# A change to a kernel

A Trainium2 kernel in raw Bass. Each change is traced through the code before it is run; then its result is given, and at the end why.

## The inputs

From the reference program:

~~~python
D_MODEL = 1024
BATCH = 1
SEQ = 256
DEPTH = 2
N_MEM = 256
D_FF = 2816
EPS = 1e-6
GLA_HEADS = 4
GLA_DK = D_MODEL // 2 // GLA_HEADS
GLA_DV = D_MODEL // GLA_HEADS
GLA_GATE_RANK = 16
GLA_GATE_TAU = 16.0
GLA_CHUNK = 64
MLA_HEADS = 8
MLA_Q_RANK = 384
MLA_KV_RANK = 256
MLA_NOPE = 128
MLA_ROPE = 64
MLA_DV = 128
ROPE_BASE = 10000.0
Q_BLOCK = 128
MEM_HEADS = 4
MEM_DH = 128
MEM_Q_WIDTH = MEM_HEADS * MEM_DH
MIX_WIDTH = D_MODEL + MEM_Q_WIDTH
GLA_WIDTHS = (GLA_HEADS * GLA_DK, GLA_HEADS * GLA_DK, GLA_HEADS * GLA_DV,
              GLA_GATE_RANK, GLA_HEADS * GLA_DV, MEM_Q_WIDTH)
GLA_IN = sum(GLA_WIDTHS)
GLA_SPLITS = tuple(int(c) for c in np.cumsum(GLA_WIDTHS)[:-1])
MLA_WIDTHS = (MLA_Q_RANK, MLA_KV_RANK, MLA_ROPE, MEM_Q_WIDTH)
MLA_IN = sum(MLA_WIDTHS)
MLA_SPLITS = tuple(int(c) for c in np.cumsum(MLA_WIDTHS)[:-1])
N_GLA = (DEPTH + 1) // 2
N_MLA = DEPTH // 2
RET_HEADS = 4
RET_QK_DIM = 128
RET_V_DIM = 256
MLSTM_HEADS = 4
MLSTM_QK_DIM = 128
def setup_inputs(seed=0):
    out = dict(first_inputs(seed))
    for name, value in second_inputs(seed + 1).items():
        if name != "x":
            out[name + "_2"] = value
    return out
def setup_inputs(seed=0):
    import zlib
    import numpy as np
    out = dict(_drawn_inputs(seed))
    spreads = {}
    factors = {'ffn1_norm': 3.849,
     'ffn2_norm': 5.106,
     'mix_norm': 2.693,
     'mem_norm': 8.0,
     'memq_norm': 8.0,
     'memk_norm': 8.0,
     'gla_b_alpha': 2.801,
     'gla_out_norm': 5.767,
     'mla_q_norm': 8.0,
     'mla_kv_norm': 8.0,
     'mla_qn_norm': 8.0,
     'mla_qr_norm': 8.0,
     'mla_kn_norm': 8.0,
     'mla_kr_norm': 8.0,
     'b_merge_2': 8.0,
     'conv_b_2': 8.0,
     'ret_norm_g_2': 26.29,
     'mlstm_norm_g_2': 190.991}
    for name, (base, spread) in spreads.items():
        noise = np.random.default_rng([zlib.crc32(name.encode()), seed]).standard_normal(out[name].shape)
        drawn = base * np.exp(spread * noise) if base else spread * noise
        out[name] = __import__('jax').numpy.asarray(drawn.astype(out[name].dtype))
    for name, factor in factors.items():
        out[name] = (out[name] * factor).astype(out[name].dtype)
    return out
~~~

## The kernel

This version passes the check below. Parts that the changes do not touch are left out, as marked.

~~~python
from contextlib import ExitStack
import numpy as np
import concourse.bass as bass
from concourse import mybir
F32 = mybir.dt.float32
F32R = mybir.dt.float32r
BF16 = mybir.dt.bfloat16
U32 = mybir.dt.uint32
ACT = mybir.ActivationFunctionType
ALU = mybir.AluOpType
AX_X = mybir.AxisListType.X
P = 128
T = 256
D = 1024
DT = D // P
# ... lines 16 to 19 left out
HEADS = 4
# ... lines 21 to 43 left out
B2 = _n[0]
B2_IN, B2_RET, B2_ML, B2_OUT, B2_FFN = (
    _take(n) for n in (IN2_SLOTS, PROJ_SLOTS, PROJ_SLOTS, PROJ_SLOTS, FFN_SLOTS))
LAYER2_SLOTS = _n[0] - B2
SLOTS = B2 + LAYERS * LAYER2_SLOTS
AHEAD = 2
assert SLOTS % RING == 0 and LAYER2_SLOTS % RING == 0 and B2 % RING == 0
PARAMS = {}
for _name, _w in (("ffn1_norm0", 8), ("ffn1_norm1", 8), ("ffn2_norm0", 8), ("ffn2_norm1", 8), ("mix_norm0", 8),
# ... lines 53 to 55 left out
    PARAMS[_name] = (sum(w for _, w in PARAMS.values()), _w)
NPARAM = sum(w for _, w in PARAMS.values())
PARAMS2 = {}
for _name, _w in (("b_merge", 16), ("conv_w", 32), ("conv_b", 8), ("ret_g", 8), ("ml_g", 8), ("ln1_g", 8),
                  ("ln1_b", 8), ("ln2_g", 8), ("ln2_b", 8), ("b_if", 1)):
    PARAMS2[_name] = (sum(w for _, w in PARAMS2.values()), _w)
NPARAM2 = sum(w for _, w in PARAMS2.values())
CONSTS = {}
for _group in ((("ones", 128), ("ident", 128)),
# ... lines 65 to 67 left out
    _at = 0 if "ones" in dict(_group) else NCOMMON
# ... lines 69 to 71 left out
    if "ones" in dict(_group):
        NCOMMON = _at
NCONST = max(o + w for o, w in CONSTS.values())
# ... lines 75 to 78 left out
def build(nc, d_slots, d_x, d_mem, d_params, d_params2, d_consts, d_out):
    with ExitStack() as ctx:
        def sb(name, shape, dt=F32):
            return ctx.enter_context(nc.sbuf_tensor(name, shape, dt))
        def sem(name):
            return ctx.enter_context(nc.semaphore(name))
# ... lines 85 to 106 left out
        def par2(name, i=0):
            o, _ = PARAMS2[name]
            return lp[:, o + i:o + i + 1]
# ... lines 110 to 130 left out
        ones, ones_half, ident = const("ones"), const("ones_half"), const("ident")
        acc = banks(0, 4, DT, T)
        gate_ps, up_ps = banks(4, 1, 512), banks(5, 1, 512)
        loaded = sem("loaded")
        raw_full = [sem(f"raw_full{j}") for j in range(RING)]
        hi_ready, lo_ready, slot_used = sem("hi_ready"), sem("lo_ready"), sem("slot_used")
        consts_set = sem("consts_set")
        evicted = sem("evicted")
        ffn_gate, ffn_silu, ffn_scaled = sem("ffn_gate"), sem("ffn_silu"), sem("ffn_scaled")
        ffn_mul, ffn_hh, ffn_hl = sem("ffn_mul"), sem("ffn_hh"), sem("ffn_hl")
        fin_hi, fin_lo, fin_step, fin_sq = sem("fin_hi"), sem("fin_lo"), sem("fin_step"), sem("fin_sq")
        fin_sums, fin_log, fin_factor = sem("fin_sums"), sem("fin_log"), sem("fin_factor")
        consts_loaded, mem_loaded, consts2_loaded = sem("consts_loaded"), sem("mem_loaded"), sem("consts2_loaded")
        mem_sq_done, mem_sums_done, mem_log, mem_factor = sem("mem_sq"), sem("mem_sums"), sem("mem_log"), sem("mem_factor")
        mem_step, mix_step = sem("mem_step"), sem("mix_step")
        mix_sq = sem("mix_sq")
        mem_normed, mem_hi_ready, mem_lo_ready = sem("mem_normed"), sem("mem_hi"), sem("mem_lo")
        x_done = sem("x_done")
        rms_sq, rms_act, rms_pe, rms_dve = sem("rms_sq"), sem("rms_act"), sem("rms_pe"), sem("rms_dve")
        split_hi, split_lo = sem("split_hi"), sem("split_lo")
        gla_act, gla_dve, gla_pe, gla_norm = sem("gla_act"), sem("gla_dve"), sem("gla_pe"), sem("gla_norm")
        att_act, att_dve, att_pe = ([sem(f"att_{e}{n}") for n in range(4)] for e in ("act", "dve", "pe"))
        att_masked, mla_sq = sem("att_masked"), sem("mla_sq")
# ... lines 154 to 160 stand in the diff
        ln_hi, ln_lo, ln_out = sem("ln_hi"), sem("ln_lo"), sem("ln_out")
        stored = sem("stored")
        def act_log(act):
            act.preload_act_table_set("natural_log")
        def act_log_exp(act):
            act.preload_act_table_set("natural_log_exp_and_others")
        def act_hi(act, c, r=0):
# ... lines 168 to 176 left out
        def pe_weight(pe, out, j, o, hi, lo, start, stop, n=P):
            pe.matmul(out, whi[:, j, o:o + n], hi, start=start, stop=False, skip_group_check=True)
            pe.matmul(out, whi[:, j, o:o + n], lo, start=False, stop=False, skip_group_check=True)
            return pe.matmul(out, wlo[:, j, o:o + n], hi, start=False, stop=stop, skip_group_check=True)
# ... lines 181 to 186 left out
        def pe_pair_first(pe, out, j, at, ready):
            pe.matmul(out, zeros[:, 0:P], zeros[:, :], start=True, stop=False, skip_group_check=True)
# ... lines 189 to 204 left out
        def pe_acc_slot(pe, j, hi, lo):
            for kk in range(2):
                for m in range(DT):
                    last = pe_weight(pe, acc[:, m], j, kk * D + m * P, hi(kk), lo(kk), False, False)
            return last
        def pe_clear_acc(pe):
            for b in range(4):
                pe.matmul(ps[:, b, :], zeros[:, 0:P], zeros[:, :], start=True, stop=False, skip_group_check=True)
        def act_split(act, src, hi):
            act.activation(hi, src, ACT.Copy).then_inc(split_hi, 1)
        def dve_split(dve, n, src, hi, lo):
            dve.wait_ge(split_hi, n + 1)
            dve.tensor_tensor(lo, src, hi.bitcast(F32), ALU.subtract).then_inc(split_lo, 1)
        RA = steps("log", "factor")
        def act_rms_square(act, src, squares):
            act.activation(squares, src, ACT.Square).then_inc(rms_sq, 1)
        def act_rms_factor(act, n, sums, factor, dim, exact=False):
            act.wait_ge(rms_pe, n + 1)
            act.activation(factor, sums, ACT.Ln, scale=1.0 / dim, bias=eps[:, 0:1]).then_inc(rms_act, 1)
            if exact:
                act_log_exp(act)
            act.wait_ge(rms_act, RA("log", n))
            act.activation(factor, factor, ACT.Exp, scale=-0.5).then_inc(rms_act, 1)
        def pe_rms(pe, n, plan, mat=None, squares=None):
# ... lines 229 to 232 left out
            for out, tiles in plan:
                for i, t in enumerate(tiles):
                    last = pe.matmul(out, ones if mat is None else mat, t, start=(i == 0), stop=(i == len(tiles) - 1),
                                     skip_group_check=True)
            last.then_inc(rms_pe, 1)
        SQUARE_STEPS = 7
        def pool_squares(pool, n, ready, src, sq, step, done):
            first = n * (SQUARE_STEPS - 1)
            for i in range(4):
# ... lines 242 to 244 left out
                pool.tensor_tensor(v, w, w, ALU.mult).then_inc(step, 1)
                if i:
                    pool.wait_ge(step, first + 2 * i)
                    pool.tensor_tensor(sq[:, 0:2], sq[:, 0:2], v, ALU.add).then_inc(done if i == 3 else step, 1)
# ... lines 249 to 259 left out
        def pair(v):
            return v.rearrange("p (a b) -> p a b", a=2)
        def pe_ffn(pe, f, c, r3, parts=None, between=None):
# ... lines 263 to 271 left out
            def down(i, s, i3, hi, lo, first=False):
# ... lines 273 to 276 left out
                pe_acc_slot(pe, (c + s) % RING, lambda kk: hi[:, kk], lambda kk: lo[:, kk]).then_inc(slot_used, 1)
# ... lines 278 to 286 left out
            if parts is None:
                pe.wait_ge(consts_loaded, 32)
                pe.wait_ge(fin_sq, f + 1)
                for k in range(2):
                    last = pe.matmul(ffn_sums, ones, sq_ffn[:, k], start=(k == 0), stop=(k == 1), skip_group_check=True)
# ... lines 292 to 312 left out
        def act_ffn(act, f, c, r3, normed, after_first=None, then=None):
            fb = f * FPAIRS
            def silu(i, gate_slots, src):
                if normed:
# ... lines 317 to 322 left out
            def hidden_hi(i, used, hi):
# ... lines 324 to 326 left out
                act.activation(flat(hi), hidden, ACT.Copy).then_inc(ffn_hh, 1)
            act_hi(act, c + 2, r3)
            act_hi(act, c + 3, r3)
            if normed:
                act_log_exp(act)
                act.wait_ge(fin_sums, f + 1)
                act.activation(stat[:, :], ffn_sums, ACT.Ln, scale=1.0 / D, bias=eps[:, 0:1]).then_inc(fin_log, 1)
# ... lines 334 to 353 left out
        def dve_ffn(dve, f, c, r3, normed, before_last=None, then=None):
            fb = f * FPAIRS
            def gate(i, gate_slots, src):
                if normed:
                    dve.wait_ge(slot_used, gate_slots + c + 3 * r3)
                    dve.wait_ge(ffn_silu, fb + i)
                    dve.tensor_tensor(pair(gate_n), pair(src), bcast(stat[:, :], 2), ALU.mult).then_inc(ffn_gate, 1)
                    dve.wait_ge(ffn_silu, fb + i + 1)
                    dve.tensor_tensor(pair(silu_t), pair(silu_t), bcast(stat[:, :], 2), ALU.mult).then_inc(ffn_scaled, 1)
            def mul(i, up_slots, src=up_ps):
                dve.wait_ge(slot_used, up_slots + c + 3 * r3)
                if normed:
# ... lines 366 to 370 left out
            def hidden_lo(i, hi, lo):
                dve.wait_ge(ffn_hh, fb + i + 1)
                dve.tensor_tensor(flat(lo), hidden, flat(hi).bitcast(F32), ALU.subtract).then_inc(ffn_hl, 1)
            dve_lo(dve, c + 2, r3)
            dve_lo(dve, c + 3, r3)
            if normed:
# ... lines 377 to 398 left out
        def dve_add(dve, slots, scale, then=None):
            dve.wait_ge(slot_used, slots)
            for k in range(DT):
                dve.scalar_tensor_tensor(x[:, k], acc[:, k], scale, x[:, k], ALU.mult, ALU.add).then_inc(x_done, 1)
# ... lines 403 to 420 left out
        def pe_scores(pe, n, b, products):
            for h in range(HEADS):
                for t in range(2):
                    pairs = products(h, t)
                    for i, (q, k) in enumerate(pairs):
                        last = pe.matmul(att_tile(n, att_ps(n, b), t)[:, h], q, k[:, 0:att_keys(n, t)], start=(i == 0),
                                         stop=(i == len(pairs) - 1), skip_group_check=True)
# ... lines 428 to 445 left out
        def dve_att_max(dve, n, b, probs):
# ... lines 447 to 449 left out
            if n in ATT_MLA:
                dve.tensor_tensor(att_view(n, probs), src, bcast(const("causal"), HEADS), ALU.add).then_inc(att_masked, 1)
# ... lines 452 to 458 left out
        def act_att_exp(act, n, b, probs):
# ... lines 460 to 463 left out
            for h in range(HEADS):
                for t in range(2):
                    last = act.activation(att_tile(n, out, t)[:, h], att_tile(n, src, t)[:, h], ACT.Exp, scale=ATT_SCALE[n],
                                          bias=neg_max[:, t, h:h + 1], accum_out=row_sum[:, t, h:h + 1])
# ... lines 468 to 514 left out
        def act_mem_factor(act):
            act_log_exp(act)
            act.wait_ge(mem_sums_done, 1)
            act.activation(stat_mem[:, :], mem_sums, ACT.Ln, scale=1.0 / D, bias=eps[:, 0:1]).then_inc(mem_log, 1)
# ... lines 519 to 532 left out
        def pe_mem(pe, c, n, e):
            pe.wait_ge(mem_lo_ready, n + 1)
            for s in range(4):
                pe.wait_ge(lo_ready, c + s + 1)
                if e + s >= 3:
                    pe.wait_ge(evicted, e + s - 2)
# ... lines 539 to 542 left out
        def act_mem(act, c, n, e):
            def evict(s):
                act.wait_ge(slot_used, c + s + 1)
                src = ps[:, 4 + (e + s) % 3, :]
                if s < 2:
                    act.activation(flat(mem_k[:, 2 * s:2 * s + 2]), src, ACT.Copy).then_inc(evicted, 1)
                else:
                    act.activation(mem_v[:, :, 256 * (s - 2):256 * (s - 1)], pair(src), ACT.Copy).then_inc(evicted, 1)
# ... lines 551 to 568 left out
            act.wait_ge(evicted, e + 4)
# ... lines 570 to 599 left out
        E_MEM, E_IN, E_B2 = (0, 18), (4, 22), 27
# ... lines 601 to 625 left out
        def pe_gla(pe):
            c = L0_IN
            def run(a, b, tok=False):
                for s in range(a, b):
                    pe.wait_ge(lo_ready, c + s + 1)
                    pe.wait_ge(evicted, E_IN[0] + s - 3)
                    f = pe_pair_tok if tok else pe_pair
                    f(pe, ps[:, 4 + (E_IN[0] + s - 1) % 3, :], (c + s) % RING, MIX_AT).then_inc(slot_used, 1)
# ... lines 634 to 641 left out
            pe.wait_ge(rms_act, RA("log", RMS_MEMK[0]))
# ... lines 643 to 651 left out
            pe.wait_ge(rms_act, RA("log", RMS_MEMQ[0]))
            pe.wait_ge(gla_dve, GD("k2b"))
            for h in range(HEADS):
# ... lines 655 to 662 left out
                last = pe.matmul(ps[0:64, h, 448:512], g_k1[:, q0 + P:q0 + P + 64], qi(3), start=True, stop=True,
                                 skip_group_check=True)
# ... lines 665 to 667 left out
            pe.wait_ge(evicted, E_IN[0] + S_R - 1)
# ... lines 669 to 679 left out
            pe.wait_ge(evicted, E_MEM[1])
            pe.wait_ge(rms_dve, RMS_MEMQ[0] + 1)
            pe_scores(pe, 0, 4, lambda h, t: [(g_qm[:, h, t * P:(t + 1) * P], mem_k[:, h])])
            pe.wait_ge(rms_act, RA("log", RMS_GLA))
# ... lines 684 to 697 left out
        def act_gla(act):
# ... lines 699 to 701 left out
            def copy(s, out, func=ACT.Copy):
                act_hi(act, c + s + 2)
                used(s)
                src = ps[:, 4 + (E_IN[0] + s - 1) % 3, :]
                act.activation(out, src if len(out.shape) == 2 else pair(src), func).then_inc(evicted, 1)
# ... lines 707 to 722 left out
            act.activation(g_t0, g_t0, ACT.Ln, bias=1.0).then_inc(gla_act, 1)
# ... lines 724 to 732 left out
            act.wait_ge(evicted, E_IN[0] + S_V - 1)
# ... lines 734 to 758 left out
            act.activation(g_r[:, 6:8], pair(ps[:, 4 + (E_IN[0] + S_R + 2) % 3, :]), ACT.Silu).then_inc(evicted, 1)
# ... lines 760 to 772 left out
        def dve_gla(dve):
            def lo(s):
                dve_lo(dve, L0_IN + s + 2)
# ... lines 776 to 784 left out
            dve.wait_ge(gla_act, GA("log"))
            dve.scalar_tensor_tensor(g_z, g_z, 0.0, g_t0, ALU.min, ALU.subtract).then_inc(gla_dve, 1)
            dve.wait_ge(gla_dve, GD("min"))
            dve.tensor_tensor_scan(g_b, const("chunk_scan"), g_z, 0.0, ALU.mult, ALU.add).then_inc(gla_dve, 1)
# ... lines 789 to 793 left out
            dve.wait_ge(evicted, E_IN[0] + S_QM - 1)
# ... lines 795 to 842 left out
            for g in range(2):
# ... lines 844 to 853 left out
                dve.wait_ge(evicted, E_IN[0] + S_R + 1 + 2 * g)
# ... lines 855 to 897 left out
        def pe_mla(pe):
            c = L1_IN
            def run(a, b):
                for s in range(a, b):
                    pe.wait_ge(lo_ready, c + s + 1)
                    pe.wait_ge(evicted, E_IN[1] + s - 2)
                    pe_pair(pe, ps[:, 4 + (E_IN[1] + s) % 3, :], (c + s) % RING, MIX_AT).then_inc(slot_used, 1)
            pe.wait_ge(lo_ready, c + 1)
            pe.wait_ge(evicted, E_IN[1] - 2)
            pe_pair_first(pe, ps[:, 4 + E_IN[1] % 3, :], c % RING, MIX_AT, lambda k: pe_mix_tile(pe, 1, k)).then_inc(slot_used, 1)
            pe_head_norm(pe, RMS_MEMK[1], memk_sq)
            run(1, 4)
            pe.wait_ge(rms_sq, RMS_LAT + 1)
            for i, (k0, n, _, dim) in enumerate(LATENTS):
                for k in range(n):
                    last = pe.matmul(banks(2, 2, 4, T)[:, i], ones_half if dim == 64 else ones, m_lat_sq[:, k0 + k],
                                     start=(k == 0), stop=(k == n - 1), skip_group_check=True)
            last.then_inc(rms_pe, 1)
            run(4, 5)
            c = L1_UP
            def chunk(i):
# ... lines 919 to 921 left out
                if i < 2:
                    pe.wait_ge(evicted, E_B2)
                else:
                    pe.wait_ge(mla_dve, MD(f"copy{i - 2}"))
# ... lines 926 to 960 left out
            pe.wait_ge(rms_act, RA("log", RMS_CHUNK + 1))
# ... lines 962 to 983 left out
            pe.wait_ge(rms_act, RA("log", RMS_CHUNK + 4))
# ... lines 985 to 1003 left out
        def act_mla(act):
            c = L1_IN
            def copy(s):
                act.wait_ge(slot_used, c + s + 1)
                act.activation(flat(m_in[:, 2 * s:2 * s + 2]), ps[:, 4 + (E_IN[1] + s) % 3, :], ACT.Copy).then_inc(evicted, 1)
            act_hi(act, c + 2)
            copy(0)
            act_rms_factor(act, RMS_MEMK[1], head_sums, memk_factor, 128, exact=True)
            act_hi(act, c + 3)
            copy(1)
            act_hi(act, c + 4)
            copy(2)
            act.wait_ge(evicted, E_IN[1] + 3)
# ... lines 1017 to 1019 left out
            copy(3)
# ... lines 1021 to 1023 left out
            for i, (_, _, _, dim) in enumerate(LATENTS):
                last = act.activation(m_lat_factor[:, i], banks(2, 2, 4, T)[:, i], ACT.Ln, scale=1.0 / dim, bias=eps[:, 0:1])
            last.then_inc(rms_act, 1)
            act.wait_ge(rms_act, RA("log", n))
# ... lines 1028 to 1030 left out
            copy(4)
            act_split(act, m_lat[:, 3:5], in_hi[:, 7:9])
            act.wait_ge(evicted, E_B2)
# ... lines 1034 to 1071 left out
        def pool_mla(pool):
            for i, (v, _, _) in enumerate(CHUNKS):
                pool.wait_ge(mla_dve, MD(f"copy{i}"))
# ... lines 1075 to 1077 left out
        def dve_mla(dve):
# ... lines 1079 to 1095 left out
            dve.tensor_tensor(m_kr, m_kr, m_kr_t, ALU.add).then_inc(mla_dve, 1)
            dve_split(dve, SPLIT_LAT + 1, m_lat[:, 3:5], in_hi[:, 7:9], in_lo[:, 7:9])
            c = L1_UP
            def copy(i):
                wait_chunk(dve, i)
                dve.tensor_copy(CHUNKS[i][0], chunk_ps(i)).then_inc(mla_dve, 1)
# ... lines 1102 to 1104 left out
            copy(0)
            dve_lo(dve, c + 3)
            dve_head_norm(dve, RMS_MEMQ[1], flat(m_qm), "memq1", m_qm_factor)
            copy(1)
            dve_lo(dve, c + 4)
            norm(0)
            copy(2)
            norm(1)
            copy(3)
# ... lines 1114 to 1118 left out
            dve.tensor_tensor(m_qr, m_qr, m_qr_t, ALU.add).then_inc(mla_dve, 1)
            norm(2)
            copy(4)
# ... lines 1122 to 1141 left out
        r_qk, r_g, l_qk, l_og = view(0, 8, T), view(2048, 8, T), view(4096, 8, T), view(6144, 8, T)
        gate_a, gate_b = view(8192, 8, T), view(10240, 8, T)
        r_v, l_v = view(12288, 2, 1024), view(14336, 2, 1024)
        scores2 = view(16384, HEADS, 384)
        r_swap, c_sq = view(16384, 8, T), view(16384, 8, T)
# ... lines 1147 to 1149 left out
        ones_row = ones[0:4, 0:1].to_broadcast([4, T])
        def pe_scores2(pe, q, k):
            for h in range(HEADS):
                pe.matmul(ps[:, h, 0:P], k[:, h, P:T], q[:, h, P:T], start=True, stop=True, skip_group_check=True)
                last = pe.matmul(ps[:, h, P:384], k[:, h, 0:P], q[:, h, :], start=True, stop=True, skip_group_check=True)
            return last
        def pe_values2(pe, v):
            for h in range(HEADS):
                for d in range(2):
                    o = ps[:, h, d * T:(d + 1) * T]
                    w = slice(h * 256 + d * P, h * 256 + (d + 1) * P)
                    pe.matmul(o, v[:, 0, w], scores2[:, h, P:384], start=True, stop=False, skip_group_check=True)
                    last = pe.matmul(o[:, P:T], v[:, 1, w], scores2[:, h, 0:P], start=False, stop=True, skip_group_check=True)
            return last
        CA = steps("square", "log", "factor")
        CP = steps("mean", "var")
# ... lines 1166 to 1179 stand in the diff
                v = src[:, 2 * h:2 * h + 2]
                last = dve.scalar_tensor_tensor(v, bcast(head_mean[:, h], 2), -1.0 / 256, v, ALU.mult, ALU.add)
            last.then_inc(cen_dve, 1)
        def act_head_square(act, n, src):
            act.wait_ge(cen_dve, CD("centred", n))
            act.activation(c_sq, src, ACT.Square).then_inc(cen_act, 1)
        def act_head_factor(act, n):
            act.wait_ge(cen_pe, CP("var", n))
            act.activation(stat2[:, :], banks(2, 2, 1024), ACT.Ln, scale=1.0 / 256, bias=eps[:, 1:2]).then_inc(cen_act, 1)
            act.wait_ge(cen_act, CA("log", n))
            act.activation(stat2[:, :], stat2[:, :], ACT.Exp, scale=-0.5).then_inc(cen_act, 1)
        def dve_head_scale(dve, n, src):
            dve.wait_ge(cen_act, CA("factor", n))
            for h in range(HEADS):
                v = src[:, 2 * h:2 * h + 2]
                last = dve.tensor_tensor(v, v, bcast(stat2[:, h * T:(h + 1) * T], 2), ALU.mult)
            last.then_inc(cen_dve, 1)
        ln_mean, ln_var = banks(4, 1, T), banks(5, 1, T)
        def dve_ln_pair(dve, i, new):
            v = x[:, 2 * i:2 * i + 2]
            dve.scalar_tensor_tensor(v, v, DEEP_ALPHA, new, ALU.mult, ALU.add).then_inc(ln_x, 1)
        def pe_ln_mean(pe, n, i):
            pe.wait_ge(ln_x, 4 * n + i + 1)
            for k in (2 * i, 2 * i + 1):
                last = pe.matmul(ln_mean, ones, x[:, k], start=(k == 0), stop=(k == DT - 1), skip_group_check=True)
            if i == 3:
                last.then_inc(ln_mean_done, 1)
        def pe_ln_var(pe, n):
            for i in range(4):
                pe.wait_ge(ln_sq, 4 * n + i + 1)
                for k in (2 * i, 2 * i + 1):
                    last = pe.matmul(ln_var, ones, c_sq[:, k], start=(k == 0), stop=(k == DT - 1), skip_group_check=True)
            last.then_inc(ln_var_done, 1)
        def dve_ln_centre(dve, n):
            dve.wait_ge(ln_mean_done, n + 1)
            for i in range(4):
                v = x[:, 2 * i:2 * i + 2]
                dve.scalar_tensor_tensor(v, bcast(ln_mean, 2), -1.0 / D, v, ALU.mult, ALU.add).then_inc(ln_cen, 1)
        def act_ln_factor(act, n):
            act_log_exp(act)
            for i in range(4):
                act.wait_ge(ln_cen, 4 * n + i + 1)
                act.activation(c_sq[:, 2 * i:2 * i + 2], x[:, 2 * i:2 * i + 2], ACT.Square).then_inc(ln_sq, 1)
            act.wait_ge(ln_var_done, n + 1)
            act.activation(stat[:, :], ln_var, ACT.Ln, scale=1.0 / D, bias=eps[:, 1:2]).then_inc(ln_log, 1)
            act.wait_ge(ln_log, n + 1)
            act.activation(stat[:, :], stat[:, :], ACT.Exp, scale=-0.5).then_inc(ln_factor, 1)
        def act_ln_parts(act, n, shift):
            for k in range(DT):
                act.wait_ge(ln_z, DT * n + k + 1)
                act.activation(in_hi[:, k], x[:, k], ACT.Identity, bias=par2(shift, k)).then_inc(ln_hi, 1)
        def dve_ln_parts(dve, n, gain, shift):
            dve.wait_ge(ln_factor, n + 1)
            def lo(k):
                dve.wait_ge(ln_hi, DT * (n + 1) + k + 1)
                dve.scalar_tensor_tensor(in_lo[:, k], x[:, k], par2(shift, k), in_hi[:, k].bitcast(F32), ALU.add, ALU.subtract)\
                    .then_inc(ln_lo, 1)
            for k in range(DT):
                dve.scalar_tensor_tensor(x[:, k], x[:, k], par2(gain, k), stat[:, :], ALU.mult, ALU.mult).then_inc(ln_z, 1)
# ... lines 1239 to 1242 left out
        def pool_ln_shift(pool, n, shift):
            for k in range(DT):
                pool.wait_ge(ln_lo, DT * (n + 1) + k + 1)
                pool.tensor_scalar(x[:, k], x[:, k], par2(shift, k), None, ALU.add).then_inc(ln_out, 1)
        def ln_part(n):
            return lambda pe, k: pe.wait_ge(ln_lo, DT * n + k + 1)
        TA = steps("out")
# ... lines 1250 to 1252 left out
        r_o = view(12288, 8, T)
        LA = steps("i", "f", "abs", "exp", "log", "en", "aT", "conv0", "conv1", "conv2", "conv3", "en_b", "decays")
        LD = steps("logf", "b", "a", "m", "nm", *(f"conv{g}_{d}" for g in range(4) for d in range(4)), "x", "scores",
                   "neg_den", "denom", *(f"recip{h}" for h in range(HEADS)), "out", "gated")
        LP_ = steps("aT", "bcast", "scores", "den", "out")
        l_c, l_o = r_qk, r_g
# ... lines 1259 to 1264 left out
        S_RQK, S_GATES, S_RV, S_MQK, S_MV, S_RG, S_MO, S_GA, S_GB = 0, 4, 5, 9, 13, 17, 21, 25, 29
        def pair2(s):
            return s - (s > S_GATES)
        def bank2(s):
            return ps[:, 4 + (E_B2 + pair2(s)) % 3, :]
        def layer2_pe(pe, l):
            r3 = l * (LAYER2_SLOTS // RING)
            er = l * PAIRS2
            sp = SPLIT_B2 + l * SPLITS2
            def slot(s, tok=False, ready=None):
                pe.wait_ge(lo_ready, B2 + s + 1 + 3 * r3)
                pe.wait_ge(evicted, E_B2 + pair2(s) - 2 + er)
                j = (B2 + s) % RING
                if ready is not None:
                    last = pe_pair_first(pe, bank2(s), j, range(DT), ready)
                else:
                    last = (pe_pair_tok if tok else pe_pair)(pe, bank2(s), j)
                last.then_inc(slot_used, 1)
            def run(a, b, tok=False):
                for s in range(a, b):
                    slot(s, tok)
            n = 2 * l
            slot(S_RQK, ready=lambda k: ln_part(n)(pe, k))
            run(S_RQK + 1, S_GATES)
            pe.wait_ge(lo_ready, B2 + S_GATES + 1 + 3 * r3)
            for k in range(DT):
                last = pe_weight(pe, ps[:, 7, 0:T], (B2 + S_GATES) % RING, k * 256, in_hi[:, k], in_lo[:, k], k == 0, k == DT - 1)
            last.then_inc(slot_used, 1)
            run(S_RV, S_RV + 2, True)
            pe.wait_ge(ret_dve, TD("turned3", l))
            pe_scores2(pe, r_q, r_k).then_inc(ret_pe, 1)
            run(S_RV + 2, S_MQK, True)
            pe.wait_ge(ml_act, LA("en", l))
            for t in range(2):
                last = pe.matmul(ps[:, 7, 256 + 4 * t:260 + 4 * t], rows[0:4, ROW_A, t * P:(t + 1) * P], ident[0:4, 0:4],
                                 start=True, stop=True, skip_group_check=True)
            last.then_inc(ml_pe, 1)
            run(S_MQK, S_MQK + 1)
# ... lines 1303 to 1338 stand in the diff
                    out = ps[:, bank + i, :]
                    if i == 0:
                        last = pe_pair_first(pe, out, c % RING, at, ready)
                    else:
                        last = pe_pair(pe, out, (c + i) % RING, at)
                    last.then_inc(slot_used, 1)
                    yield i
            def parts(at):
                def ready(k):
# ... lines 1348 to 1354 stand in the diff
            for _ in proj(B2_ML, 4, ML_AT, parts({0: 4, 4: 5, 6: 6})):
                pass
            pe.wait_ge(mix_dve, XD("ret3", l))
            for i in proj(B2_OUT, 0, range(DT), parts({0: 7, 2: 8, 4: 9, 6: 10})):
                if i:
                    pe_ln_mean(pe, n, i - 1)
# ... lines 1361 to 1366 left out
        def layer2_act(act, l):
            r3 = l * (LAYER2_SLOTS // RING)
            er = l * PAIRS2
            n = 2 * l
            def used(s):
                act.wait_ge(slot_used, B2 + s + 1 + 3 * r3)
            def hi(s):
                act_hi(act, B2 + s + 2, r3)
            def copy(s, out, func=ACT.Copy):
                hi(s)
                used(s)
                src = bank2(s) if len(out.shape) == 2 else pair(bank2(s))
                act.activation(out, src, func).then_inc(evicted, 1)
            def copy_turned(s):
                hi(s)
                used(s)
                act.activation(r_qk[:, 2 * s:2 * s + 2], pair(bank2(s)), ACT.Copy)
# ... lines 1384 to 1390 stand in the diff
                                          bias=par2("b_merge", (8 if out is gate_b else 0) + 2 * i + m))
                last.then_inc(evicted, 1)
            def row(r, src, func, step, **kw):
                act.activation(rows[0:4, r], src, func, **kw).then_inc(ml_act, 1)
                return step
            def conv_silu(g):
                act.wait_ge(ml_dve, LD(f"conv{g}_3", l))
                for m in (2 * g, 2 * g + 1):
                    last = act.activation(l_c[:, m], l_c[:, m], ACT.Silu, bias=par2("conv_b", m))
# ... lines 1400 to 1402 left out
            hi(S_GATES)
# ... lines 1404 to 1406 left out
            act.activation(rows[0:4, ROW_I], ps[0:4, 7, 0:T], ACT.Identity, bias=lp[0:4, o:o + 1]).then_inc(ml_act, 1)
            act.activation(rows[0:4, ROW_F], ps[32:36, 7, 0:T], ACT.Identity, bias=lp[32:36, o:o + 1]).then_inc(ml_act, 1)
# ... lines 1409 to 1413 left out
            act.activation(rows[0:4, ROW_E], rows[0:4, ROW_E], ACT.Ln, bias=1.0).then_inc(ml_act, 1)
            def values(s, v, i):
                copy(s, v[:, :, 256 * i:256 * i + 256])
            values(S_RV, r_v, 0)
            values(S_RV + 1, r_v, 1)
            values(S_RV + 2, r_v, 2)
            act.wait_ge(ml_dve, LD("nm", l))
            act.activation(rows[0:4, ROW_E], rows[0:4, ROW_B], ACT.Exp).then_inc(ml_act, 1)
            values(S_RV + 3, r_v, 3)
            act.wait_ge(ml_pe, LP_("aT", l))
            act.activation(a_t, ps[:, 7, 256:264], ACT.Copy).then_inc(ml_act, 1)
            copy(S_MQK, l_qk[:, 0:2])
            act.wait_ge(ret_pe, TP("out", l))
# ... lines 1427 to 1443 stand in the diff
            act.activation(scores2, scores2, ACT.Exp, scale=-1.0).then_inc(ml_act, 1)
            copy(S_RG, r_g[:, 0:2], ACT.Silu)
            for i in range(1, 4):
# ... lines 1447 to 1471 stand in the diff
            act_hi(act, B2_RET + 3, r3)
            act_hi(act, B2_ML, r3)
            act_hi(act, B2_ML + 1, r3)
            act.wait_ge(slot_used, B2_ML + 3 * r3)
            act_split(act, l_o[:, 4:6], in_hi[:, 8:10])
            act_split(act, l_o[:, 6:8], in_hi[:, 10:12])
            act_hi(act, B2_ML + 2, r3)
            def mix(i):
                act.wait_ge(mix_dve, XD(f"mix{i}", l))
                act_split(act, gate_a[:, 2 * i:2 * i + 2], in_hi[:, 2 * i:2 * i + 2])
# ... lines 1482 to 1496 left out
        def layer2_dve(dve, l):
            r3 = l * (LAYER2_SLOTS // RING)
            er = l * PAIRS2
            n = 2 * l
            sp = SPLIT_B2 + l * SPLITS2
            def lo(s):
                dve_lo(dve, B2 + s + 2, r3)
            def turn(p):
                v, w = r_qk[:, 2 * p:2 * p + 2], r_swap[:, 2 * p:2 * p + 2]
                dve.wait_ge(evicted, E_B2 + p + 1 + er)
# ... lines 1507 to 1509 left out
                dve.tensor_tensor(v, v, w, ALU.add).then_inc(ret_dve, 1)
            def conv(g):
                dve.wait_ge(evicted, E_B2 + pair2(S_MQK) + g + 1 + er)
                for d in range(4):
                    if d:
                        dve.wait_ge(ml_dve, LD(f"conv{g}_{d - 1}", l))
                    for m in (2 * g, 2 * g + 1):
                        w = par2("conv_w", 8 * (3 - d) + m)
                        if d == 0:
                            last = dve.tensor_scalar(l_c[:, m], l_qk[:, m], w, None, ALU.mult)
                        else:
                            last = dve.scalar_tensor_tensor(l_c[:, m, d:T], l_qk[:, m, 0:T - d], w, l_c[:, m, d:T],
                                                            ALU.mult, ALU.add)
                    last.then_inc(ml_dve, 1)
            def recip(h):
                v = l_rd[:, h * T:(h + 1) * T]
                dve.reciprocal(v, v).then_inc(ml_dve, 1)
# ... lines 1527 to 1532 left out
            dve.wait_ge(ml_act, LA("log", l))
            dve.scalar_tensor_tensor(rows[0:4, ROW_F], rows[0:4, ROW_F], 0.0, rows[0:4, ROW_E], ALU.min, ALU.subtract)\
                .then_inc(ml_dve, 1)
            dve.wait_ge(ml_dve, LD("logf", l))
            dve.tensor_tensor_scan(rows[0:4, ROW_B], ones_row, rows[0:4, ROW_F], 0.0,
                                   ALU.mult, ALU.add).then_inc(ml_dve, 1)
            dve.wait_ge(ml_dve, LD("b", l))
            dve.tensor_tensor(rows[0:4, ROW_A], rows[0:4, ROW_I], rows[0:4, ROW_B], ALU.subtract).then_inc(ml_dve, 1)
            dve.wait_ge(ml_dve, LD("a", l))
            dve.tensor_tensor_scan(rows[0:4, ROW_M], rows[0:4, ROW_A], rows[0:4, ROW_A], 0.0, ALU.max, ALU.max)\
                .then_inc(ml_dve, 1)
            dve.wait_ge(ml_dve, LD("m", l))
            dve.scalar_tensor_tensor(rows[0:4, ROW_B], rows[0:4, ROW_B], -1.0, rows[0:4, ROW_M], ALU.mult, ALU.subtract)\
                .then_inc(ml_dve, 1)
            lo(7)
            dve.wait_ge(ret_pe, TP("scores", l))
            dve.tensor_tensor(scores2, ps[:, 0:4, 0:384], const("ret_decay").rearrange("p (h c) -> p h c", h=HEADS), ALU.mult)\
                .then_inc(ret_dve, 1)
            lo(8)
            lo(9)
            lo(10)
# ... lines 1554 to 1569 stand in the diff
            for h in range(HEADS):
                dve.scalar_tensor_tensor(scores2[:, h, 0:P], ps[:, h, P:T], a_t[:, 4 + h:5 + h], mask[:, 0:P],
                                         ALU.subtract, ALU.max)
                last = dve.scalar_tensor_tensor(scores2[:, h, P:384], ps[:, h, 0:T], a_t[:, h:h + 1], mask[:, P:384],
                                                ALU.subtract, ALU.max)
            last.then_inc(ml_dve, 1)
# ... lines 1576 to 1593 stand in the diff
            last.then_inc(ret_dve, 1)
            dve.wait_ge(ret_dve, TD("gated", l))
            dve.wait_ge(ml_pe, LP_("out", l))
            dve.wait_ge(ml_dve, LD("recip3", l))
            for h in range(HEADS):
                last = dve.tensor_tensor(l_o[:, 2 * h:2 * h + 2], pair(ps[:, h, :]), bcast(l_rd[:, h * T:(h + 1) * T], 2), ALU.mult)
# ... lines 1600 to 1617 stand in the diff
            def ret_out(i):
                v = gate_a[:, 2 * i:2 * i + 2]
                dve.wait_ge(slot_used, B2_RET + i + 1 + 3 * r3)
                dve.wait_ge(evicted, E_B2 + pair2(S_GB) + er)
                dve.tensor_tensor(v, v, pair(ps[:, i, :]), ALU.mult).then_inc(mix_dve, 1)
            def mix(i):
                v, w = gate_a[:, 2 * i:2 * i + 2], gate_b[:, 2 * i:2 * i + 2]
                dve.wait_ge(slot_used, B2_ML + i + 1 + 3 * r3)
                dve.wait_ge(evicted, E_B2 + PAIRS2 + er)
                dve.tensor_tensor(w, w, pair(ps[:, 4 + i, :]), ALU.mult).then_inc(mix_dve, 1)
                dve.wait_ge(mix_dve, XD(f"ml{i}", l))
                dve.tensor_tensor(v, v, w, ALU.add).then_inc(mix_dve, 1)
            def mix_lo(i):
                k = slice(2 * i, 2 * i + 2)
                dve_split(dve, sp + 6 + i, gate_a[:, k], in_hi[:, k], in_lo[:, k])
# ... lines 1633 to 1639 stand in the diff
            ret_out(1)
            dve_lo(dve, B2_ML, r3)
            ret_out(2)
            dve_lo(dve, B2_ML + 1, r3)
            dve_split(dve, sp + 4, l_o[:, 4:6], in_hi[:, 8:10], in_lo[:, 8:10])
            dve_split(dve, sp + 5, l_o[:, 6:8], in_hi[:, 10:12], in_lo[:, 10:12])
            ret_out(3)
# ... lines 1647 to 1670 left out
            dve.wait_ge(ln_out, DT * (n + 1))
            for i in range(4):
                dve_ln_pair(dve, i, acc[:, 2 * i:2 * i + 2])
            dve_ln_centre(dve, n + 1)
            dve_ln_parts(dve, n + 1, "ln2_g", "ln2_b")
        def layer2_pool(pool, l):
            if l:
# ... lines 1678 to 1683 stand in the diff
        STAGES = ((L0_FFN1, L0_MEM, L0_FFN2, L0_OUT), (L1_FFN1, L1_MEM, L1_FFN2, L1_OUT))
        X_BEFORE = (0, 1, 2, 4)
        def x_tile(f):
            def wait(engine, k):
                if f == 0:
                    if k == 0:
# ... lines 1690 to 1819 left out
def _constants():
# ... lines 1821 to 1826 left out
    put("ones", np.ones((128, 128), f))
# ... lines 1828 to 1830 left out
    before = (i[:, None] <= i[None]).astype(f)
# ... lines 1832 to 1836 left out
    gamma = np.log(f(1.0) - np.power(f(2.0), f(-5.0) - np.arange(4, dtype=f))).astype(f)
# ... lines 1838 to 1856 left out
def kernel(**inputs):
# ... lines 1858 to 1903 left out
        for name, src in (("ffn1_norm", "ffn1_norm"), ("ffn2_norm", "ffn2_norm"), ("mix_norm", "mix_norm"),
                          ("mem_norm", "mem_norm"), ("memq", "memq_norm"), ("memk", "memk_norm")):
# ... lines 1906 to 1908 left out
    for n in range(2):
# ... lines 1910 to 1912 left out
        of = {"b_merge": "b_merge_2", "conv_w": "conv_w_2", "conv_b": "conv_b_2", "ret_g": "ret_norm_g_2",
              "ml_g": "mlstm_norm_g_2", "ln1_g": "ln1_g_2", "ln1_b": "ln1_b_2", "ln2_g": "ln2_g_2", "ln2_b": "ln2_b_2"}
# ... lines 1915 to 1927 left out
~~~

## The check

Each version is built for the chip and then run in the instruction-level simulator with its race detector on. The run must end, and the outputs must be finite and agree with the reference within bounds. A version can fail by a data race, a semaphore race, a deadlock, NaN or inf, wrong values, a read of memory that it has not written, or a refusal by the build. The simulator fills memory that was never written with NaN and refuses most reads of bytes that still belong to an earlier tile.

## Change 1, to the kernel above

~~~diff
--- before.py
+++ after.py
@@ -154,7 +154,7 @@
         mla_act, mla_dve, mla_pe, mla_turn = sem("mla_act"), sem("mla_dve"), sem("mla_pe"), sem("mla_turn")
         ret_act, ret_dve, ret_pe = sem("ret_act"), sem("ret_dve"), sem("ret_pe")
         ml_act, ml_dve, ml_pe = sem("ml_act"), sem("ml_dve"), sem("ml_pe")
-        cen_act, cen_dve, cen_pe = sem("cen_act"), sem("cen_dve"), sem("cen_pe")
+        cen_act, cen_dve, cen_pe, cen_pool = sem("cen_act"), sem("cen_dve"), sem("cen_pe"), sem("cen_pool")
         mix_dve, lp_ready = sem("mix_dve"), sem("lp_ready")
         ln_x, ln_mean_done, ln_cen, ln_sq = sem("ln_x"), sem("ln_mean"), sem("ln_cen"), sem("ln_sq")
         ln_var_done, ln_log, ln_factor, ln_z = sem("ln_var"), sem("ln_log"), sem("ln_factor"), sem("ln_z")
@@ -1166,14 +1166,18 @@
         CD = steps("centred", "normed")
         head_mean, head_var = banks(0, 2, HEADS, T), banks(2, 2, HEADS, T)
         stat2 = sb("stat2", [P, 1024])
-        def pe_head_sums(pe, out, src):
-            for h in range(HEADS):
-                for i in range(2):
-                    last = pe.matmul(out[:, h], ones, src[:, 2 * h + i], start=(i == 0), stop=(i == 1), skip_group_check=True)
+        def pool_head_add(pool, src):
+            pool.tensor_tensor(c_sq[:, 0:DT:2], src[:, 0:DT:2], src[:, 1:DT:2], ALU.add).then_inc(cen_pool, 1)
+        def pool_head_norm(pool, n, src):
+            pool_head_add(pool, src)
+            pool.wait_ge(cen_act, CA("square", n))
+            pool_head_add(pool, c_sq)
+        def pe_head_sums(pe, n, step):
+            out = head_mean if step == "mean" else head_var
+            pe.wait_ge(cen_pool, CP(step, n))
+            for h in range(HEADS):
+                last = pe.matmul(out[:, h], ones, c_sq[:, 2 * h], start=True, stop=True, skip_group_check=True)
             last.then_inc(cen_pe, 1)
-        def pe_head_var(pe, n):
-            pe.wait_ge(cen_act, CA("square", n))
-            pe_head_sums(pe, head_var, c_sq)
         def dve_head_centre(dve, n, src):
             dve.wait_ge(cen_pe, CP("mean", n))
             for h in range(HEADS):
@@ -1303,36 +1307,34 @@
             pe.wait_ge(ret_dve, TD("scores", l))
             pe.wait_ge(evicted, E_B2 + pair2(S_MQK) + er)
             pe_values2(pe, r_v).then_inc(ret_pe, 1)
-            run(S_MQK + 1, S_MQK + 2)
-            pe.wait_ge(ret_act, TA("out", l))
-            pe_head_sums(pe, head_mean, r_o)
-            run(S_MQK + 2, S_MV)
-            pe_head_var(pe, n)
-            run(S_MV, S_MV + 3, True)
+            run(S_MQK + 1, S_MQK + 3)
+            pe_head_sums(pe, n, "mean")
+            run(S_MQK + 3, S_MV)
+            run(S_MV, S_MV + 2, True)
+            pe_head_sums(pe, n, "var")
+            run(S_MV + 2, S_RG, True)
             pe.wait_ge(cen_act, CA("factor", n))
             for h in range(HEADS):
                 last = pe.matmul(ps[:, h, :], const("sel")[0:4, h * P:(h + 1) * P],
                                  rows[0:4, ROW_M:ROW_E + 1, :].rearrange("p a b -> p (a b)"), start=True, stop=True)
             last.then_inc(ml_pe, 1)
-            run(S_MV + 3, S_RG, True)
-            run(S_RG, S_RG + 2)
+            run(S_RG, S_RG + 3)
             pe.wait_ge(ml_act, LA("decays", l))
             pe_scores2(pe, l_q, l_k).then_inc(ml_pe, 1)
-            run(S_RG + 2, S_RG + 3)
+            run(S_RG + 3, S_MO)
             pe.wait_ge(ml_dve, LD("scores", l))
             for h in range(HEADS):
                 pe.matmul(den[:, h], ones, scores2[:, h, P:384], start=True, stop=False, skip_group_check=True)
                 last = pe.matmul(den[:, h, P:T], ones, scores2[:, h, 0:P], start=False, stop=True, skip_group_check=True)
             last.then_inc(ml_pe, 1)
-            run(S_RG + 3, S_MO + 1)
+            run(S_MO, S_MO + 2)
             pe.wait_ge(ml_dve, LD("denom", l))
             pe_values2(pe, l_v).then_inc(ml_pe, 1)
-            run(S_MO + 1, S_GA + 2)
-            pe.wait_ge(ml_dve, LD("out", l))
-            pe_head_sums(pe, head_mean, l_o)
-            run(S_GA + 2, S_GB)
-            pe_head_var(pe, n + 1)
-            run(S_GB, B2_RET - B2)
+            run(S_MO + 2, S_GA + 3)
+            pe_head_sums(pe, n + 1, "mean")
+            run(S_GA + 3, S_GB + 2)
+            pe_head_sums(pe, n + 1, "var")
+            run(S_GB + 2, B2_RET - B2)
             def proj(c, bank, at, ready):
                 for i in range(4):
                     pe.wait_ge(lo_ready, c + i + 1 + 3 * r3)
@@ -1348,7 +1350,7 @@
                     if k in at:
                         pe.wait_ge(split_lo, sp + at[k])
                 return ready
-            pe.wait_ge(cen_dve, CD("normed", n + 1))
+            pe.wait_ge(cen_act, CA("log", n + 1))
             for _ in proj(B2_RET, 0, RET_AT, parts({0: 1, 4: 2, 6: 3})):
                 pass
             pe.wait_ge(evicted, E_B2 + PAIRS2 + er)
@@ -1384,7 +1386,6 @@
                 act.activation(r_swap[0:64, 2 * s:2 * s + 2], pair(bank2(s))[64:128], ACT.Copy)
                 act.activation(r_swap[64:128, 2 * s:2 * s + 2], pair(bank2(s))[0:64], ACT.Copy).then_inc(evicted, 1)
             def merge_gate(s, out, i):
-                hi(s)
                 used(s)
                 for m in range(2):
                     last = act.activation(out[:, 2 * i + m], pair(bank2(s))[:, m], ACT.Sigmoid,
@@ -1427,17 +1428,17 @@
             act.activation(flat(r_o), banks(0, 4, 2048), ACT.Copy).then_inc(ret_act, 1)
             copy(S_MQK + 1, l_qk[:, 2:4])
             copy(S_MQK + 2, l_qk[:, 4:6])
+            copy(S_MQK + 3, l_qk[:, 6:8])
             act_head_square(act, n, r_o)
-            copy(S_MQK + 3, l_qk[:, 6:8])
             values(S_MV, l_v, 0)
+            values(S_MV + 1, l_v, 1)
             act_log_exp(act)
             act_head_factor(act, n)
-            values(S_MV + 1, l_v, 1)
+            values(S_MV + 2, l_v, 2)
             conv_silu(0)
             conv_silu(1)
-            values(S_MV + 2, l_v, 2)
+            values(S_MV + 3, l_v, 3)
             conv_silu(2)
-            values(S_MV + 3, l_v, 3)
             conv_silu(3)
             act.wait_ge(ml_dve, LD("x", l))
             act.activation(l_en.rearrange("p (h t) -> p h t", h=HEADS), ps[:, 0:4, T:2 * T], ACT.Copy).then_inc(ml_act, 1)
@@ -1447,25 +1448,25 @@
                 copy(S_RG + i, r_g[:, 2 * i:2 * i + 2], ACT.Silu)
             for i in range(4):
                 copy(S_MO + i, l_og[:, 2 * i:2 * i + 2], ACT.Sigmoid)
-            merge_gate(S_GA, gate_a, 0)
-            merge_gate(S_GA + 1, gate_a, 1)
-            merge_gate(S_GA + 2, gate_a, 2)
+            for i in range(4):
+                hi(S_GA + i)
+                merge_gate(S_GA + i, gate_a, i)
+            hi(S_GB)
             act_head_square(act, n + 1, l_o)
-            merge_gate(S_GA + 3, gate_a, 3)
             merge_gate(S_GB, gate_b, 0)
+            hi(S_GB + 1)
+            merge_gate(S_GB + 1, gate_b, 1)
+            hi(S_GB + 2)
             act_log_exp(act)
             act_head_factor(act, n + 1)
-            merge_gate(S_GB + 1, gate_b, 1)
+            merge_gate(S_GB + 2, gate_b, 2)
             act.wait_ge(ret_dve, TD("gated", l))
             act_split(act, r_o[:, 0:4], in_hi[:, 8:12])
-            merge_gate(S_GB + 2, gate_b, 2)
             hi(S_GB + 3)
             used(S_GB + 3)
             act_split(act, r_o[:, 4:6], in_hi[:, 0:2])
             act_split(act, r_o[:, 6:8], in_hi[:, 2:4])
-            for m in range(2):
-                last = act.activation(gate_b[:, 6 + m], pair(bank2(S_GB + 3))[:, m], ACT.Sigmoid, bias=par2("b_merge", 14 + m))
-            last.then_inc(evicted, 1)
+            merge_gate(S_GB + 3, gate_b, 3)
             act_hi(act, B2_RET + 2, r3)
             act.wait_ge(ml_dve, LD("gated", l))
             act_split(act, l_o[:, 0:4], in_hi[:, 4:8])
@@ -1554,16 +1555,16 @@
             dve.wait_ge(lp_ready, l + 1)
             conv(0)
             lo(11)
+            conv(1)
+            lo(12)
             dve_head_centre(dve, n, r_o)
-            lo(12)
-            conv(1)
             lo(13)
             conv(2)
             lo(14)
+            conv(3)
+            lo(15)
+            lo(16)
             dve_head_scale(dve, n, r_o)
-            lo(15)
-            conv(3)
-            lo(16)
             dve.wait_ge(ml_pe, LP_("bcast", l))
             dve.wait_ge(ml_act, LA("aT", l))
             mask = const("ml_mask")
@@ -1576,18 +1577,18 @@
             lo(17)
             lo(18)
             lo(19)
+            lo(20)
             dve.wait_ge(ml_pe, LP_("scores", l))
             dve.scalar_tensor_tensor(scores2, ps[:, 0:4, 0:384], 128 ** -0.5, scores2, ALU.mult, ALU.mult).then_inc(ml_dve, 1)
-            lo(20)
+            lo(21)
             dve.wait_ge(ml_pe, LP_("den", l))
             dve.scalar_tensor_tensor(l_rd, banks(0, 2, 1024), -1.0, l_en, ALU.mult, ALU.max).then_inc(ml_dve, 1)
             dve.wait_ge(ml_dve, LD("neg_den", l))
             dve.tensor_tensor(l_rd, banks(0, 2, 1024), l_rd, ALU.max).then_inc(ml_dve, 1)
             dve.wait_ge(ml_dve, LD("denom", l))
             for h in range(HEADS):
-                lo(21 + h)
+                lo(22 + h)
                 recip(h)
-            lo(25)
             dve.wait_ge(evicted, E_B2 + pair2(S_MO) + er)
             for m in range(DT):
                 last = dve.scalar_tensor_tensor(r_o[:, m], r_o[:, m], par2("ret_g", m), r_g[:, m], ALU.mult, ALU.mult)
@@ -1600,18 +1601,12 @@
             last.then_inc(ml_dve, 1)
             lo(26)
             lo(27)
+            lo(28)
             dve_head_centre(dve, n + 1, l_o)
-            lo(28)
             lo(29)
             lo(30)
-            dve_head_scale(dve, n + 1, l_o)
             lo(31)
             dve_split(dve, sp, r_o[:, 0:4], in_hi[:, 8:12], in_lo[:, 8:12])
-            dve.wait_ge(evicted, E_B2 + pair2(S_GA) + er)
-            dve.wait_ge(cen_dve, CD("normed", n + 1))
-            for m in range(DT):
-                last = dve.scalar_tensor_tensor(l_o[:, m], l_o[:, m], par2("ml_g", m), l_og[:, m], ALU.mult, ALU.mult)
-            last.then_inc(ml_dve, 1)
             lo(32)
             dve_split(dve, sp + 1, r_o[:, 4:6], in_hi[:, 0:2], in_lo[:, 0:2])
             dve_split(dve, sp + 2, r_o[:, 6:8], in_hi[:, 2:4], in_lo[:, 2:4])
@@ -1633,7 +1628,13 @@
             def out(i):
                 dve.wait_ge(slot_used, B2_OUT + i + 1 + 3 * r3)
                 dve_ln_pair(dve, i, pair(ps[:, i, :]))
+            dve_head_scale(dve, n + 1, l_o)
             dve_lo(dve, B2_RET + 2, r3)
+            dve.wait_ge(evicted, E_B2 + pair2(S_GA) + er)
+            dve.wait_ge(cen_dve, CD("normed", n + 1))
+            for m in range(DT):
+                last = dve.scalar_tensor_tensor(l_o[:, m], l_o[:, m], par2("ml_g", m), l_og[:, m], ALU.mult, ALU.mult)
+            last.then_inc(ml_dve, 1)
             dve_split(dve, sp + 3, l_o[:, 0:4], in_hi[:, 4:8], in_lo[:, 4:8])
             ret_out(0)
             dve_lo(dve, B2_RET + 3, r3)
@@ -1678,6 +1679,10 @@
                 pool.wait_ge(ln_out, 2 * DT * l)
             pool.tensor_copy(lp[:, :], params2[:, l * NPARAM2:(l + 1) * NPARAM2]).then_inc(lp_ready, 1)
             pool.wait_ge(lp_ready, l + 1)
+            pool.wait_ge(ret_act, TA("out", l))
+            pool_head_norm(pool, 2 * l, r_o)
+            pool.wait_ge(ml_dve, LD("out", l))
+            pool_head_norm(pool, 2 * l + 1, l_o)
             pool_ln_shift(pool, 2 * l, "ln1_b")
             pool_ln_shift(pool, 2 * l + 1, "ln2_b")
         block = ctx.enter_context(nc.Block())
~~~

### Trace

1. The hunks in order.
   - Semaphores: `cen_pool` is added.
   - Helpers: `pool_head_add` writes even tiles of `c_sq`, `pool_head_norm` does it twice, and `pe_head_sums` makes four single-shot matmuls into banks 0-1 or 2-3 after a `cen_pool` wait. `pe_head_var` goes.
   - PE: runs of slots are regrouped; the waits on `ret_act` "out" and `ml_dve` "out" go; the wait before `proj(B2_RET...)` becomes `cen_act` "log".
   - ACT: `merge_gate` loses its `hi(s)`; copies, squares and factors are reordered.
   - DVE: `lo`, `conv`, centre and scale are reordered; the second `dve_head_scale` and the l_o gating move later.
   - Pool: two `pool_head_norm` calls come before `pool_ln_shift`.

2. Counts of `cen_pool`. Each norm increments twice. PE waits `CP("mean", n)` = 2n+1 and `CP("var", n)` = 2n+2. For l=0 that is 1, 2, 3, 4 and for l=1 it is 5 to 8, matching the Pool order. Only Pool increments, and increment 2 needs `CA("square", n)`, which needs "centred", which needs PE's mean. No wait can be met by another increment.

3. Does the first Pool write hit live bytes? `c_sq` is `view(16384, 8, T)`; `scores2` starts at the same 16384 and spans 1536 elements. `pe_values2(pe, r_v)` reads it. Pool waits `ret_act, TA("out", l)`; ACT copies r_o only after `act.wait_ge(ret_pe, TP("out", l))`, on the last value matmul. PE matmuls complete in order, so the reads are over. That also fills r_o before Pool reads it.

4. The second use. Pool waits `ml_dve, LD("out", l)`, which DVE raises after `LP_("out", l)`, so PE has finished with `scores2`. The same wait covers DVE's reads of banks 0-3 before PE overwrites banks 0-1, through `cen_pool` 3. The removed PE wait on LD "out" is thus carried by Pool, and the removed `ret_act` wait likewise by `cen_pool` 1.

5. In-place chain on `c_sq`. PE reads mean tiles and raises `cen_pe`; DVE centres; ACT waits "centred" and squares over `c_sq`; Pool waits "square" and adds even and odd; PE waits 2n+2. DVE changes r_o only after PE's mean, which follows Pool's read of it. The next writer of `scores2` is DVE after LP_ "bcast", which PE issues after `cen_act` "factor", itself after PE's var. The Trainium skill's GPSIMD engine reference warns that two consecutive Pool instructions are not ordered across cores; here outputs and inputs keep their partitions and a semaphore chain through ACT stands between them.

6. Sums. Mean of head h needs tiles 2h and 2h+1; `0:DT:2` and `1:DT:2` give 0,2,4,6 and 1,3,5,7, and PE takes `c_sq[:, 2 * h]`. Shapes are [128,4,256] on all three. All operands are SBUF views, so Pool may touch them. Each matmul has start and stop; two heads share a bank, but nothing accumulates later, so clearing bits does no harm. `ones` with `c_sq` tiles is a pairing `pe_ln_var` already uses. Stepped slices appear nowhere else printed; the dimension is a plain free one with stride 512.

7. Slot flow, first half. `hi(s)` and `lo(s)` prepare slot s+2, and 3*r3 with `B2 % RING` implies a ring of 3, so slot s+2 needs slot s-1 used. S_MQK is 9, S_MV 13, S_RG 17. PE: 10, 11, mean, 12, 13, 14, var, 15, 16, factor wait. Slot 13 wants lo(11), after conv(0); slot 14 wants lo(12), after conv(1), before the centre. ACT's hi(12) follows used(11); square follows used(12), and PE reaches 12 without the square. Slot 14 wants pair 11 evicted, which precedes the square. Var then completes. ACT evicts 13 and 14 before `act_head_factor`; PE used both before var. Slot 16 wants lo(14) and hi(14), the latter inside `values(S_MV + 1)`. No cycle.

8. DVE at lo(16) wants hi(16) in `values(S_MV + 3)`, behind conv_silu(0), (1); those convs are earlier on DVE. `dve_head_scale` then finds the factor done. PE bcast overwrites banks 0-3 after the factor, so the centre and Ln reads are over.

9. Middle. PE runs 17, 18, 19 before `pe_scores2`. Slot 19 wants lo(17), after DVE's "x" and ACT's "decays", neither needing the scores. lo(20) before the scores wait needs slot 19 used and hi(20), reached after used(19): PE has run 19. lo(21) before "den" needs slot 20 used; PE runs `run(S_RG + 3, S_MO)` = 20 first. Slots 21, 22 need lo(19), lo(20). After "denom", 23 to 27 need lo(21) to lo(25), all in the recip loop or before; every one is issued, so the dropped `lo(25)` line is replaced by `lo(22 + h)` at h=3.

10. Second half. lo(28) comes before the centre and needs slot 27 used and hi(28); PE runs 27 before the mean, and ACT's hi(28) follows used(27). PE then runs 28, 29, 30 with lo(26), lo(27), lo(28), with evictions through 27. ACT has hi(29), square, gate 29, hi(30), gate 30, hi(31), factor; used(30) is met before var. Slots 31, 32 use lo(29), lo(30). `hi(S_GB + 3)` remains, so hi covers 25 to 32 once each.

11. Gate 27 may now be written to `gate_a[:, 4:6]` before LD "out", since slot 27 moved ahead of it. Could `l_rd` lie there, still being read? Its definition is in left-out lines; no printed line shows an overlap, so nothing can be concluded.

12. PE's wait became "log". `proj` writes banks 0-3: DVE's reading of banks 0-1 ended before "square", ACT's of 2-3 ends with "log". `dve_head_scale` reads no bank, only `stat2` and l_o. That closes the bank question.

13. Tail. DVE splits r_o (sp to sp+2) before the scale; ACT's splits need only "gated" of r_o. Then scale, `dve_lo(B2_RET + 2)`, whose `act_hi` stands before ACT's wait on LD "gated", then the l_o gating with its `cen_dve` "normed" wait kept, then split sp+3. Split order on ACT and DVE agrees. ml_dve order stays out, gated.

14. Weighing: no printed line gives a fault. The riskiest new access is Pool's write of `c_sq` over `scores2`, closed by `pool.wait_ge(ml_dve, LD("out", l))` and the `ret_act` wait. The remaining doubt is the hidden placement of `l_rd`. The forecast is that it will pass.

Verdict before the run: it passes the check (chance of passing: 82 in 100).

### Result

The version passed the check.

## Why change 1 passed

A near version deadlocked:

~~~text
DeadlockException: Deadlock detected!
simulate(): machine quiescent with 21 timeline(s) still parked — deadlock:
  core 0 I-10848: parked on SemWait { wait: SyncWait { sync_type: semaphore, id: 105, ant_name: Some("lo_ready"), wait_mode: sem_ge_reg, wait_value: None, wait_reg: Some("SP_tmp_74") }, receive_overhead_ns: 0 }
  core 0 I-1286: parked on SemWait { wait: SyncWait { sync_type: semaphore, id: 168, ant_name: Some("ml_dve"), wait_mode: sem_ge_reg, wait_value: None, wait_reg: Some("Activation_tmp_1283") }, receive_overhead_ns: 8 }
[cut]
~~~

From that version to this one:

~~~diff
--- before.py
+++ after.py
@@ -1566,5 +1566,4 @@
             lo(16)
             dve_head_scale(dve, n, r_o)
-            lo(17)
             dve.wait_ge(ml_pe, LP_("bcast", l))
             dve.wait_ge(ml_act, LA("aT", l))
@@ -1576,4 +1575,5 @@
                                                 ALU.subtract, ALU.max)
             last.then_inc(ml_dve, 1)
+            lo(17)
             lo(18)
             lo(19)
~~~

The deciding order is where DVE issues `lo(17)`. `hi(s)` calls `act_hi(act, B2 + s + 2, r3)`, and `lo(s)` calls `dve_lo` for the same slot, so `lo(17)` needs ACT's `hi(17)`. That stands inside `copy(S_RG, r_g[:, 0:2], ACT.Silu)`, after `act.wait_ge(ml_dve, LD("x", l))`. DVE raises "x" with the `last.then_inc(ml_dve, 1)` that closes the `scores2` loop. In this version `lo(17)` follows that increment, so ACT can go on to `hi(17)`.

The near version put `lo(17)` right after `dve_head_scale(dve, n, r_o)`, ahead of the loop. DVE then waits for ACT, and ACT waits for "x", which DVE has not reached. The message shows Activation parked on `ml_dve` (I-1286) and SP parked on `lo_ready` (I-10848), as starved weight loading would be. It prints neither wait value, so "x" as the step is likely, not shown. The rule comes from the code: each engine's stream is in order, and an increment placed behind a blocked wait never fires.

The new Pool writes to `c_sq` over `scores2` are closed by `pool.wait_ge(ret_act, TA("out", l))` and `pool.wait_ge(ml_dve, LD("out", l))`.

On a chip. No chip run of this version is shown, and a pass in the simulator leaves that open.

The trace in hindsight. The forecast was right. Step 9 decided it: slot 19 wants `lo(17)`, "after DVE's "x" and ACT's "decays", neither needing the scores", which is the order the near version broke. Steps 3 to 5 close the buffer that Pool now writes.

Step 7's "Slot 14 wants pair 11 evicted" holds when the pair is named by its slot, as the trace names the others: `pair2(14)` is 13, so the wait is for `E_B2 + 11`, eleven pairs numbered 0 to 10 by `pair2`, the last being slot 11. That copy precedes the square.

Step 11 rested on the left-out definition of `l_rd`; the pass shows no race there in the simulator. The bodies of `dve_lo` and `act_hi` are also left out, so the slot-flow steps rest on their names and uses.

To carry over. When weight-slot preparation calls are regrouped across two in-order engines, check for each `lo(s)` that the other engine's matching `hi(s)` does not sit behind a wait for an increment that the first engine issues only after that `lo(s)`.
